# A change to a kernel

A Trainium2 kernel in raw Bass. Each change is traced through the code before it is run; then its result is given, and at the end why.

## The inputs

From the reference program:

~~~python
D_MODEL = 1024
BATCH = 1
SEQ = 512
DEPTH = 2
CHUNK = 64
Q_BLOCK = 128
DSA_Q_BLOCK = 64
ROPE_THETA = 10000.0
HEAD_DIM = 64
LN_EPS = 1e-5
DIFF_HEADS = 4
DIFF_V_DIM = 2 * HEAD_DIM
DSA_HEADS = 8
IDX_HEADS = 4
DSA_TOPK_MAX = 256
IDX_W_SCALE = (IDX_HEADS * HEAD_DIM) ** -0.5
FOX_HEADS = 8
N_BRANCH = 3
BRANCH_WIDTH = 512
N_EXPERTS = 32
N_GROUPS = 4
EXPERTS_PER_GROUP = N_EXPERTS // N_GROUPS
TOP_K = 2
D_EXPERT = 512
MOE_BLOCK = 128
DEEPNORM_ALPHA = (2 * DEPTH) ** 0.25
DEEPNORM_BETA = (8 * DEPTH) ** -0.25
DIFF_QK_WIDTH = DIFF_HEADS * 2 * HEAD_DIM
DIFF_V_WIDTH = DIFF_HEADS * DIFF_V_DIM
DSA_WIDTH = DSA_HEADS * HEAD_DIM
IDX_Q_WIDTH = IDX_HEADS * HEAD_DIM
FOX_WIDTH = FOX_HEADS * HEAD_DIM
IN_SPLITS = (DIFF_QK_WIDTH, DIFF_QK_WIDTH, DIFF_V_WIDTH,
             DSA_WIDTH, DSA_WIDTH, DSA_WIDTH,
             IDX_Q_WIDTH, HEAD_DIM, IDX_HEADS,
             FOX_WIDTH, FOX_WIDTH, FOX_WIDTH, FOX_HEADS,
             N_BRANCH * D_MODEL)
def setup_inputs(seed: int = 0) -> dict:
    key = jax.random.key(seed)
    ks = jax.random.split(key, 20)
    def nrm(k, shape, scale):
        return jax.random.normal(k, shape, jnp.float32) * scale
    x = nrm(ks[0], (BATCH, SEQ, D_MODEL), 1.0)
    offset = jax.random.randint(ks[1], (BATCH, 1), 0, SEQ, dtype=jnp.int32)
    positions = offset + jnp.arange(SEQ, dtype=jnp.int32)[None, :]
    return {
        'x': x,
        'positions': positions,
        'ln_in_g': 1.0 + nrm(ks[2], (D_MODEL,), 0.02),
        'ln_in_b': nrm(ks[3], (D_MODEL,), 0.02),
        'w_in': nrm(ks[4], (DEPTH, D_MODEL, IN_WIDTH), D_MODEL ** -0.5),
        'b_forget': 3.0 + nrm(ks[5], (DEPTH, FOX_HEADS), 0.5),
        'diff_lam': nrm(ks[6], (DEPTH, 4, HEAD_DIM), 0.1),
        'diff_norm_g': 1.0 + nrm(ks[7], (DEPTH, DIFF_V_DIM), 0.02),
        'w_br': nrm(ks[8], (DEPTH, N_BRANCH, BRANCH_WIDTH, D_MODEL),
                    BRANCH_WIDTH ** -0.5 * DEEPNORM_BETA),
        'w_o': nrm(ks[9], (DEPTH, D_MODEL, D_MODEL), D_MODEL ** -0.5 * DEEPNORM_BETA),
        'ln1_g': 1.0 + nrm(ks[10], (DEPTH, D_MODEL), 0.02),
        'ln1_b': nrm(ks[11], (DEPTH, D_MODEL), 0.02),
        'w_router': nrm(ks[12], (D_MODEL, N_EXPERTS), D_MODEL ** -0.5),
        'b_router': nrm(ks[13], (N_EXPERTS,), 0.01),
        'w_gate': nrm(ks[14], (DEPTH, N_EXPERTS, D_MODEL, D_EXPERT), D_MODEL ** -0.5),
        'w_up': nrm(ks[15], (DEPTH, N_EXPERTS, D_MODEL, D_EXPERT), D_MODEL ** -0.5),
        'w_down': nrm(ks[16], (DEPTH, N_EXPERTS, D_EXPERT, D_MODEL),
                      D_EXPERT ** -0.5 * DEEPNORM_BETA),
        'ln2_g': 1.0 + nrm(ks[17], (DEPTH, D_MODEL), 0.02),
        'ln2_b': nrm(ks[18], (DEPTH, D_MODEL), 0.02),
    }
def setup_inputs(seed=0):
    import zlib
    import numpy as np
    out = dict(_drawn_inputs(seed))
    spreads = {}
    factors = {'diff_norm_g': 3.552}
    for name, (base, spread) in spreads.items():
        noise = np.random.default_rng([zlib.crc32(name.encode()), seed]).standard_normal(out[name].shape)
        drawn = base * np.exp(spread * noise) if base else spread * noise
        out[name] = __import__('jax').numpy.asarray(drawn.astype(out[name].dtype))
    for name, factor in factors.items():
        out[name] = (out[name] * factor).astype(out[name].dtype)
    return out
~~~

## The kernel

This version passes the check below. Parts that the changes do not touch are left out, as marked.

~~~python
import math
from contextlib import ExitStack
import numpy as np
import concourse.bass as bass
from concourse import mybir
ALU = mybir.AluOpType
ACT = mybir.ActivationFunctionType
AX = mybir.AxisListType
F32 = mybir.dt.float32
BF16 = mybir.dt.bfloat16
I32 = mybir.dt.int32
F32R = mybir.dt.float32r
U32 = mybir.dt.uint32
P = 128
T = 512
NT = T // P
D = 1024
KD = D // P
DEPTH = 2
assert DEPTH == 2
HD = 64
# ... lines 22 to 35 left out
IDX_H = 4
W_IN = 8012
COL = dict(dq=0, dk=512, dv=1024, sq=1536, sk=2048, sv=2560, iq=3072, ik=3328, iw=3392,
           fq=3396, fk=3908, fv=4420, ff=4932, g=4940)
BRANCHES = ("f", "d", "s")
# ... lines 41 to 50 left out
NTURN = NEXP // EPT
# ... lines 52 to 70 left out
    def __init__(self, book, name, sem, turns=NTURN):
        self.book, self.sem, self.turns = book, sem, turns
# ... lines 73 to 75 left out
        book.live[name] = self.n
    def tick(self, key=None, by=1):
        s = self.book.scope
        self.n[s] += by
        if key is not None:
            self.marks[key] = (s, self.n[s])
        return by
# ... lines 83 to 96 left out
    def at(self, key, l=0, i=NTURN - 1):
        s, n = self.marks.get(key, ("pre", 0))
        return self.value(s, n, l, i)
# ... lines 100 to 105 left out
        self.totals, self.marks, self.live, self.where, self.scope = {}, {}, {}, {}, "pre"
# ... lines 107 to 114 left out
        self.read = read
def trunk(nc, book, ins, out):
# ... lines 117 to 122 left out
    with ExitStack() as ctx:
        def sb(name, shape, dt=F32):
            return ctx.enter_context(nc.sbuf_tensor(name, shape, dt))
        def signal(name, turns=NTURN):
            return Signal(book, name, ctx.enter_context(nc.semaphore(name)), turns)
        ps = ctx.enter_context(nc.psum_tensor("ps", [P, 8, 512], F32))
        bank = [Bank(book, b, ps[:, b, :], ctx.enter_context(nc.semaphore(f"bank{b}_full")),
                     ctx.enter_context(nc.semaphore(f"bank{b}_read"))) for b in range(8)]
# ... lines 131 to 139 left out
        ring = sb("ring", [P, RING, PIECE])
# ... lines 141 to 159 left out
        br = sb("br", [P, NEXP])
        b_f = sb("b_f", [P, 1])
# ... lines 162 to 164 left out
        iw = sb("iw", [P, NT, IDX_H])
# ... lines 166 to 176 left out
        iqT = scr[:, 6144:7168].rearrange("p (b t) -> p b t", t=T)
        ikT = scr[:, 7168:7680]
# ... lines 179 to 184 left out
        z_turned = [scr[:, 14336:14848], scr[:, 14848:15360]]
# ... lines 186 to 193 left out
        ffx, ffe = scr[0:8, 15360:15872], scr[0:8, 15872:16384]
# ... lines 195 to 213 left out
        iwT = scr[0:IDX_H, 5120:5632]
# ... lines 215 to 264 left out
        small_land = signal("small_land")
# ... lines 266 to 269 left out
        hi_ready = signal("hi_ready")
        lo_ready = signal("lo_ready")
# ... lines 272 to 276 left out
        moments_ready = signal("moments_ready")
        iwT_ready = signal("iwT_ready")
        rstd_ready = signal("rstd_ready")
        h_ready = signal("h_ready")
# ... lines 281 to 286 stand in the diff
        lam_exp = signal("lam_exp")
        cum_ready = signal("cum_ready")
        keep_ready = signal("keep_ready")
        max_ready = signal("max_ready")
# ... lines 291 to 331 left out
        pieces = ["idx"]
        for b in BRANCHES:
            pieces += [b + "q", b + "k", b + "v", b + "g0", b + "g1", b + "br"]
        pieces += ["wo0", "wo1"]
        in_slot = {name: n % MRING for n, name in enumerate(pieces)}
        slots = [ring[:, s, :] for s in range(RING)]
        slots += [xslot[:, 0, :], xslot[:, 1, :], scr[:, 0:PIECE], wslot[:, :], scr[:, PIECE:2 * PIECE],
# ... lines 339 to 352 stand in the diff
        def unit_part(part, name, q):
            k, c = raw_unit(name, q).shape[1:]
            return part[:, unit_no[name, q] % 2, 0:k * c].rearrange("p (k c) -> p k c", c=c)
        def wo_raw(half, k):
            return cols(in_slot[f"wo{half}"])[:, k, :]
        def wo_lo(half, k):
            return ring_r[:, in_slot[f"wo{half}"], k * 512:(k + 1) * 512]
# ... lines 360 to 365 left out
            return cols(in_slot[br + "br"], KB)[:, k, :]
        def wbr_hi(k):
            return spare_r[:, k * D:(k + 1) * D]
        def wbr_lo(br, k):
# ... lines 370 to 376 stand in the diff
                return ("g", name[0], 4 * int(name[2]) + q)
            return (name, q)
        def wait_unit_used(eng, name, q, l):
            key = unit_end(name, q)
            if key is None:
                eng.wait_ge(unit_used.sem, unit_used.at((name, q), l))
            else:
                b = book.where.get(key, 0)
                eng.wait_ge(bank[b].full.sem, bank[b].full.at(key, l))
        last_reader = {"wo0": ("m", NT - 1, 0), "wo1": ("m", NT - 1, 1)}
        for b in BRANCHES:
            last_reader[b + "br"] = ("br", b, KD - 1)
        PIECES = [(0, 0), (0, 1)] + [p_ for e in range(1, EPT - 1) for p_ in ((e, 0), (e, 1), (e - 1, 2))]
        PIECES += [(EPT - 2, 2)] + [(EPT - 1, m) for m in range(3)]
        piece_no = {p_: n for n, p_ in enumerate(PIECES)}
# ... lines 392 to 409 left out
        def half_rows(q):
            return slice(64 * q, 64 * q + 64)
        with nc.Block() as block:
            def over_load(sp, one, j, b):
# ... lines 414 to 416 left out
                for s, w in enumerate((w_gate, w_up, w_down)):
                    src = w[one, bass.ds(e, 1)].rearrange("o q p c -> p (o q c)")
                    sp.dma_start(ring[:, s, :], src).then_inc(over_w.sem, over_w.tick(by=16))
# ... lines 420 to 439 left out
                book.scope = "tail"
                eng.reg_add(blocks_before[eng.engine], blocks_before[eng.engine], n_over)
            @block.sync
            def _(sp):
# ... lines 444 to 452 stand in the diff
                    sp.dma_start(turns[half_rows(q), :].bitcast(I32), positions[0, two(q)].partition_broadcast(64)).then_inc(
                        pos_land.sem, pos_land.tick("all", 16))
                sp.dma_start(cf[:, :], c_f32).then_inc(cf_land.sem, cf_land.tick("all", 16))
                for t in range(NT):
                    sp.dma_start(h[:, t, :], x[0, tok(t), :]).then_inc(x_land[t].sem, x_land[t].tick("x", 16))
                for src, dst in ((ln_in_g, ln_params["ln0"][0]), (ln_in_b, ln_params["ln0"][1])):
                    sp.dma_start(dst, src.partition_broadcast(P)).then_inc(ln0_land.sem, ln0_land.tick("ln0", 16))
                index_weights(slice(0, 1), "idx pre")
                for src, dst in ((c_bf16, cb[:, :]),
                                 (w_router.rearrange("(k p) e -> p k e", p=P), wr[:, :].rearrange("p (k e) -> p k e", e=NEXP)),
                                 (b_router.partition_broadcast(P), br[:, :])):
                    sp.dma_start(dst, src).then_inc(const_land.sem, const_land.tick("all", 16))
                count_blocks(sp)
                with sp.Fori(0, DEPTH) as l:
                    book.scope = "layer"
                    one = bass.ds(l, 1)
                    def multiplied(key, i=NTURN - 1):
                        b = book.where.get(key, 0)
                        sp.wait_ge(bank[b].full.sem, bank[b].full.at(key, l, i))
                        alone(sp)
                    def released(name):
                        if name in last_reader:
                            multiplied(last_reader[name])
                        else:
                            sp.wait_ge(lo_ready.sem, lo_ready.at((name, 3), l))
                            alone(sp)
                    for n, name in enumerate(pieces):
                        if name == "idx":
                            continue
                        s = in_slot[name]
                        if n == MRING:
                            sp.wait_ge(h_ready.sem, h_ready.start(l))
                            alone(sp)
                            for src, dst in (
                                    (b_forget[one, :].rearrange("o c -> c o"), b_f[FFT:FFT + 8, :]),
                                    (diff_lam[one].rearrange("o a d -> (o a d)").partition_broadcast(P),
                                     lamv[:, :, :].rearrange("p a d -> p (a d)")),
                                    (c_lam[one, :].rearrange("o c -> (o c)").partition_broadcast(P), laminit[:, :]),
                                    (diff_norm_g[one, :].rearrange("o c -> (o c)").partition_broadcast(P), norm_g[:, :])):
                                sp.dma_start(dst, src).then_inc(small_land.sem, small_land.tick("all", 16))
                        if n >= MRING:
                            released(pieces[n - MRING])
                        if name[1:] == "br":
                            parts = [(w_br[one, WBR[name[0]]].rearrange("o (k p) c -> p (o k) c", p=P), cols(s, KB))]
                        elif name[:2] == "wo":
                            c = int(name[2]) * BW
                            parts = [(w_o[one, :, c:c + BW].rearrange("o (k p) c -> p (o k) c", p=P), cols(s))]
# ... lines 500 to 502 left out
                        for src, dst in parts:
                            sp.dma_start(dst, src).then_inc(land[s].sem, land[s].tick(name, 16))
                    def expert_piece(n, key, cuts=1):
                        e, m = PIECES[n]
                        s, e = expert_slot(e, m), slice(e, e + 1)
                        src = (w_gate, w_up, w_down)[m][one, e].rearrange("o q p c -> p (o q c)")
                        for q in range(cuts):
                            part = slice(q * PIECE // cuts, (q + 1) * PIECE // cuts)
                            sp.dma_start(slots[s][:, part], src[:, part]).then_inc(land[s].sem, land[s].tick(key, 16))
# ... lines 512 to 514 left out
                    for n in range(XRING):
# ... lines 516 to 522 left out
                        elif s == H_SLOT:
                            multiplied("router")
                            sp.wait_ge(rows_written.sem, rows_written.at("all", l))
# ... lines 526 to 539 left out
                    for q in range(4):
                        cut = slice(q * UNIT, (q + 1) * UNIT)
                        for w, s in ((w_gate, gate_s), (w_up, up_s)):
                            sp.dma_start(s[:, cut], w[one, last].rearrange("o q p c -> p (o q c)")[:, cut]).then_inc(
                                last_gu[q].sem, last_gu[q].tick("gu", 16))
                    used(piece_ahead(3 * EPT - 1))
                    for q in range(4):
                        cut = slice(q * UNIT, (q + 1) * UNIT)
                        sp.dma_start(down_s[:, cut], w_down[one, last].rearrange("o q p c -> p (o q c)")[:, cut]).then_inc(
                            last_down[q].sem, last_down[q].tick("down", 16))
                    used(LN_LAST)
                    for src, dst in zip((ln2_g, ln2_b), ln_params["ln2"]):
                        sp.dma_start(dst, src[one, :].rearrange("o c -> (o c)").partition_broadcast(P)).then_inc(
# ... lines 553 to 579 left out
            def _(pe):
                mm = nc.tensor.matmul
                turn = {"pj": 0}
                def free(b, l=0, i=0):
                    pe.wait_ge(bank[b].read, bank[b].full.now(l, i))
                def filled(ins, b, key):
                    book.where[key] = b
                    ins.then_inc(bank[b].full.sem, bank[b].full.tick(key))
                def in_sbuf(b, key, l=0, i=NTURN - 1):
                    pe.wait_ge(bank[b].read, bank[b].full.at(key, l, i))
# ... lines 590 to 607 left out
                def split_product(out, a, b, first, last):
                    mm(out, a[0], b[1], start=first, stop=False)
                    mm(out, a[1], b[0], start=False, stop=False)
                    return mm(out, a[0], b[0], start=False, stop=last)
                def unit(name, q, l):
                    pe.wait_ge(lo_ready.sem, lo_ready.start(l) if unit_no[name, q] < 2 else lo_ready.at((name, q), l))
                    parts = [unit_part(part, name, q) for part in (w_hi, w_lo)]
                    return lambda k, c=slice(None): [part[:, k, c] for part in parts]
                def hT(k, c=slice(None)):
                    return hT_hi[:, k, c], hT_lo[:, k, c]
                def project(key, l, name, q, b=None):
                    if b is None:
                        b = turn["pj"] % 4
                        turn["pj"] += 1
                    w = unit(name, q, l)
                    free(b, l)
                    for k in range(KD):
                        ins = split_product(bank[b].t, w(k), hT(k), k == 0, k == KD - 1)
                    filled(ins, b, key)
                def projected(keys, l, name, first=0):
                    for n, key in enumerate(keys):
# ... lines 629 to 644 stand in the diff
                            alone(pe)
                            free(6, l)
                            alone(pe)
                            for u in range(NT):
                                ins = nc.tensor.transpose(bank[6].t[:, u * IDX_H:(u + 1) * IDX_H], iwT[:, tok(u)],
                                                          ident[0:IDX_H, 0:IDX_H])
                            filled(ins, 6, "iw")
                        for hd in range(IDX_H):
                            free(hd, l)
                            rows = slice(HD * (hd % 2), HD * (hd % 2) + HD)
                            ins = mm(bank[hd].t[:, 0:width(t)], iqT[rows, hd // 2, tok(t)],
                                     ikT[rows, 0:width(t)], start=True, stop=True)
                            filled(ins, hd, ("logit", t, hd))
                    turn["pj"] = 0
                def queries_keys_values(br, l):
                    for what in "qk":
                        name = br + what
                        projected([(name, n) for n in range(KB)], l, name, int(name == "fq"))
# ... lines 663 to 677 left out
                def attention(br, l):
                    if br == "f":
                        pe.wait_ge(cum_ready.sem, cum_ready.at("cum", l))
                    else:
                        pe.wait_ge(roped.sem, roped.at((br + "k", KB - 1), l))
# ... lines 683 to 749 left out
                        filled(nc.tensor.transpose(bank[b].t[:, 0:P], onorm[n % 2], ident), b, ("on", n))
# ... lines 751 to 964 left out
                pe.wait_ge(cf_land.sem, cf_land.at("all"))
                transpose_h("ln0")
                pe.wait_ge(const_land.sem, const_land.at("all"))
                for b in range(4, 8):
                    pe.sem_inc(bank[b].full.sem, bank[b].full.tick())
                    pe.sem_inc(bank[b].read, 1)
                pe.sem_inc(over_y.sem, over_y.tick())
                count_blocks(pe)
                with pe.Fori(0, DEPTH) as l:
                    book.scope = "layer"
                    for b in range(4):
                        pe.wait_ge(bank[b].read, bank[b].full.now(l))
# ... lines 977 to 988 left out
                    for b in range(8):
                        pe.wait_ge(bank[b].read, bank[b].full.now(l))
# ... lines 991 to 998 left out
            def _(act):
                rope_n = [0]
                split = [0]
                def filled(b, key, l=0, i=NTURN - 1):
                    act.wait_ge(bank[b].full.sem, bank[b].full.at(key, l, i))
                def in_sbuf(b, key, l=0, i=NTURN - 1):
                    act.wait_ge(bank[b].read, bank[b].full.at(key, l, i))
                def copy(dst, b, src, scale=1.0):
                    nc.scalar.activation(dst, src, ACT.Copy, scale=scale).then_inc(bank[b].read, 1)
                def take_hT(key, l=0, tiles=range(NT)):
                    for t in tiles:
                        for half in range(2):
                            b = h_bank(key, t, half)
                            filled(b, (key, t, half), l)
                            nc.scalar.activation(hT_hi[:, 4 * half:4 * half + 4, tok(t)], bank[b].t.rearrange(
                                "p (k c) -> p k c", c=P), ACT.Copy).then_inc(hT_hi_ready.sem,
                                                                            hT_hi_ready.tick((key, t, half)))
                def split_to(last, l):
                    while split[0] <= unit_no[last]:
                        name, q = units[split[0]]
                        s = in_slot[name]
                        act.wait_ge(land[s].sem, land[s].start(l) if name == "idx" else land[s].at(name, l))
                        if split[0] >= 2:
                            wait_unit_used(act, *units[split[0] - 2], l)
                        nc.scalar.activation(unit_part(w_hi, name, q), raw_unit(name, q), ACT.Copy).then_inc(
                            hi_ready.sem, hi_ready.tick((name, q)))
                        split[0] += 1
                def split_first(when, l=0):
                    s = in_slot["idx"]
                    for q in range(2):
                        act.wait_ge(land[s].sem, land[s].at("idx " + when, l))
                        nc.scalar.activation(unit_part(w_hi, "idx", q), raw_unit("idx", q), ACT.Copy).then_inc(
                            hi_ready.sem, hi_ready.tick((when, q)))
                def take_z(key, l, scale=1.0, after=None):
                    r = rope_n[0]
                    rope_n[0] += 1
                    b = book.where.get(key, 0)
                    filled(b, key, l)
                    if r >= 2:
                        act.wait_ge(roped.sem, roped.at(("n", r - 2), l))
                    nc.scalar.activation(z[r % 2], bank[b].t, ACT.Copy, scale=scale).then_inc(
                        z_ready.sem, z_ready.tick(r))
                    for p0 in range(0, P, 32):
# ... lines 1042 to 1047 stand in the diff
                    copy(dst, b, bank[b].t, sc)
                def exponents(l):
                    act.wait_ge(lam_prod.sem, lam_prod.at("lam", l))
                    nc.scalar.activation(lamw[:, 4:6], lamw[:, 2:4], ACT.Exp).then_inc(lam_exp.sem, lam_exp.tick("lam"))
# ... lines 1052 to 1056 left out
                def take_projections(br, l):
                    if br != "f":
                        for c in (KD - 2, KD - 1):
                            before = BRANCHES[BRANCHES.index(br) - 1]
                            in_sbuf(c % 4, ("br", before, c), l)
                    for what in "qk":
                        for n in range(KB):
                            key = (br + what, n)
                            split_to(units[unit_no[key] + 2], l)
# ... lines 1066 to 1081 left out
                def round_branch_weight(br, k, l):
                    s = in_slot[br + "br"]
                    act.wait_ge(land[s].sem, land[s].at(br + "br", l))
                    nc.scalar.activation(wbr_hi(k), wbr_raw(br, k), ACT.Copy).then_inc(
                        wbr_rounded.sem, wbr_rounded.tick((br, k)))
                def round_heads(br, m, b):
                    nc.scalar.activation(oT_hi[:, m // NT, tok(tile_of(m))], bank[b].t[:, 0:P], ACT.Copy).then_inc(
                        o_rounded.sem, o_rounded.tick((br, m)))
                def attention(br, l):
                    first = unit_no[br + "g0", 0]
                    for n in range(NSTEP + 4):
                        if n < NSTEP:
# ... lines 1094 to 1098 left out
                            for j in range(2):
                                b = 2 * (n % 2) + j
                                nc.scalar.activation(pbuf[:, n % 2, j, 0:W], bank[b].t[:, 0:W], ACT.Exp,
                                                     bias=neg_max[n % 2][:, j:j + 1],
                                                     accum_out=psum_row[n % 2][:, j:j + 1]).then_inc(bank[b].read, 1)
# ... lines 1104 to 1140 left out
                def output_parts(l):
                    def round_weight(half, k):
                        name = f"wo{half}"
                        act.wait_ge(land[in_slot[name]].sem, land[in_slot[name]].at(name, l))
                        nc.scalar.activation(wo_hi(half, k), wo_raw(half, k), ACT.Copy).then_inc(
                            wo_rounded.sem, wo_rounded.tick((half, k)))
                    round_weight(0, 0)
                    for c in range(KD):
                        act.wait_ge(y_summed.sem, y_summed.at(c, l))
                        nc.scalar.activation(y_hi[:, c, :], y_sum, ACT.Copy).then_inc(
                            y_rounded.sem, y_rounded.tick(c))
                        if c + 1 < KD:
# ... lines 1153 to 1159 left out
                for table, angle in ((cos, angle_c), (sin, angle_s)):
                    for q in range(2):
                        for g in range(2):
                            ins = nc.scalar.activation(table[half_rows(g), two(q)], angle[half_rows(q), :], ACT.Sin)
                ins.then_inc(act_seq.sem, act_seq.tick("trig"))
                count_blocks(act)
                with act.Fori(0, DEPTH) as l:
                    book.scope = "layer"
# ... lines 1168 to 1177 stand in the diff
                        for hd in range(IDX_H):
                            filled(hd, ("logit", t, hd), l)
                            if m >= 2:
                                act.wait_ge(dve_seq.sem, dve_seq.at(("weighed", m - 2), l))
                            nc.scalar.activation(relu[m % 2][:, 0:width(t)], bank[hd].t[:, 0:width(t)],
                                                 ACT.Relu).then_inc(bank[hd].read, 1)
# ... lines 1184 to 1189 left out
                    for t in range(NT):
# ... lines 1191 to 1195 left out
                        if t == NT - 2:
# ... lines 1197 to 1200 left out
                            nc.scalar.activation(aff[:, 0:NT - 1, :], bank[6].t[:, 0:(NT - 1) * NEXP].rearrange(
                                "p (t e) -> p t e", e=NEXP), ACT.Sigmoid).then_inc(bank[6].read, 1)
# ... lines 1203 to 1240 left out
            def _(dve):
# ... lines 1242 to 1246 left out
                def filled(b, key, l=0, i=NTURN - 1):
                    dve.wait_ge(bank[b].full.sem, bank[b].full.at(key, l, i))
                def in_sbuf(b, key, l=0, i=NTURN - 1):
                    dve.wait_ge(bank[b].read, bank[b].full.at(key, l, i))
                def split_to(last, l):
                    while split[0] <= unit_no[last]:
                        name, q = units[split[0]]
                        dve.wait_ge(hi_ready.sem, hi_ready.at((name, q), l))
                        V.tensor_tensor(unit_part(w_lo, name, q), raw_unit(name, q),
                                        unit_part(w_hi, name, q).bitcast(F32), ALU.subtract).then_inc(
                            lo_ready.sem, lo_ready.tick((name, q)))
                        split[0] += 1
                def take_hT(key, t, l):
                    for half in range(2):
                        b = h_bank(key, t, half)
                        dst = slice(4 * half, 4 * half + 4), tok(t)
                        dve.wait_ge(hT_hi_ready.sem, hT_hi_ready.at((key, t, half), l))
                        V.tensor_tensor(hT_lo[:, dst[0], dst[1]], bank[b].t.rearrange("p (k c) -> p k c", c=P),
                                        hT_hi[:, dst[0], dst[1]].bitcast(F32), ALU.subtract).then_inc(bank[b].read, 1)
                def split_first(when, l=0):
                    for q in range(2):
                        dve.wait_ge(hi_ready.sem, hi_ready.at((when, q), l))
                        V.tensor_tensor(unit_part(w_lo, "idx", q), raw_unit("idx", q),
                                        unit_part(w_hi, "idx", q).bitcast(F32), ALU.subtract).then_inc(
                            lo_ready.sem, lo_ready.tick((when, q)))
# ... lines 1272 to 1274 left out
                def moments_done(key, t, l):
# ... lines 1276 to 1280 left out
                    V.tensor_scalar(lameps[:, t:t + 1], moments[:, t, 1:2], EPS, None, ALU.add).then_inc(
                        moments_ready.sem, moments_ready.tick((key, t)))
                def normalise(key, t, l):
# ... lines 1284 to 1286 left out
                    if key == "ln2":
                        for half in range(2):
                            b, cut = c_bank(t, half), slice(half * 512, (half + 1) * 512)
                            V.scalar_tensor_tensor(h[:, t, cut], bank[b].t, moments[:, t, 0:1], ln_params[key][0][:, cut],
                                                   ALU.subtract, ALU.mult).then_inc(bank[b].read, 1)
# ... lines 1292 to 1297 left out
                    V.scalar_tensor_tensor(h[:, t, :], h[:, t, :], rstd[:, t:t + 1], ln_params[key][1],
                                           ALU.mult, ALU.add).then_inc(h_ready.sem, h_ready.tick((key, t)))
# ... lines 1300 to 1333 left out
                                if t == NT + 2:
                                    split_first("next", l)
                                take_hT("ln2", t - 3, l)
                def rope(r, key, src_key, dst, l):
# ... lines 1338 to 1344 stand in the diff
                    dve.wait_ge(roped.sem, roped.now(l))
                def index_scores(l):
                    m = 0
                    for t in range(1, NT):
                        W = width(t)
                        for hd in range(IDX_H):
                            in_sbuf(hd, ("logit", t, hd), l)
                            w1 = iw[:, t, hd:hd + 1]
                            if hd == 0:
                                ins = V.tensor_scalar(score[t], relu[m % 2][:, 0:W], w1, None, ALU.mult)
                            else:
                                ins = V.scalar_tensor_tensor(score[t], relu[m % 2][:, 0:W], w1, score[t], ALU.mult,
                                                             ALU.add)
                            link(ins, l, key=("weighed", m))
# ... lines 1359 to 1365 stand in the diff
                    dve.wait_ge(ffl_ready.sem, ffl_ready.at("ffl", l))
                    link(V.scalar_tensor_tensor(ffx, ffx, 0.0, ffe, ALU.min, ALU.subtract), l)
                    link(V.memset(c_parts, 0.0), l)
                    link(V.tensor_tensor_scan(cT, zeros[0:8, 0:1].to_broadcast([8, T]), ffx, 0.0, ALU.add, ALU.add), l)
# ... lines 1370 to 1394 left out
                def attention(br, l):
# ... lines 1396 to 1403 left out
                    def normalise(n):
# ... lines 1405 to 1411 left out
                        if br == "d":
                            link(V.tensor_tensor(rcl[n % 2], r[:, 1:2], neg_lam, ALU.mult), l)
                            link(V.tensor_scalar(pb[1], pb[1], rcl[n % 2], None, ALU.mult), l)
                            V.scalar_tensor_tensor(pb[0], pb[0], r[:, 0:1], pb[1], ALU.mult, ALU.add).then_inc(
# ... lines 1416 to 1420 left out
                    def take_probs(n):
# ... lines 1422 to 1425 left out
                        V.tensor_copy(ptb[:, n % 2, 512:512 + W], bank[5].t[:, 0:W]).then_inc(bank[5].read, 1)
                    def head_norm(n):
# ... lines 1428 to 1430 left out
                        V.scalar_tensor_tensor(onorm[n % 2], bank[b].t[:, 0:P], rms[n % 2], norm_g[:, :], ALU.mult,
                                               ALU.mult).then_inc(bank[b].read, 1)
                    def low_heads(m):
# ... lines 1434 to 1436 left out
                        V.tensor_tensor(oT_lo[:, at[0], at[1]], bank[b].t[:, 0:P], oT_hi[:, at[0], at[1]].bitcast(F32),
                                        ALU.subtract).then_inc(bank[b].read, 1)
# ... lines 1439 to 1458 left out
                def last_sum(br, l):
# ... lines 1460 to 1467 left out
                    for c in range(KD):
# ... lines 1469 to 1471 left out
                        V.tensor_tensor(last_prod, gate[:, c, :], bank[b].t, ALU.mult).then_inc(bank[b].read, 1)
# ... lines 1473 to 1476 left out
                        V.tensor_tensor(y_sum, yT[:, c, :], last_prod, ALU.add).then_inc(
# ... lines 1478 to 1483 left out
                def gated_sum(br, l):
                    first = unit_no[br + "g0", 0]
                    for c in range(KD):
# ... lines 1487 to 1491 left out
                        dst = yT[:, c, :] if br == BRANCHES[0] else prod
                        V.tensor_tensor(dst, gate[:, c, :], bank[b].t, ALU.mult).then_inc(bank[b].read, 1)
                        in_sbuf(b, ("br", br, c), l)
                        if br != BRANCHES[0]:
                            V.tensor_tensor(yT[:, c, :], yT[:, c, :], prod, ALU.add).then_inc(
# ... lines 1497 to 1500 left out
                def mixer_half(t, half, l):
                    filled(4 + t, ("m", t, half), l)
                    hh = h[:, t, half * 512:(half + 1) * 512]
                    V.scalar_tensor_tensor(hh, hh, ALPHA, bank[4 + t].t, ALU.mult, ALU.add).then_inc(
                        bank[4 + t].read, 1)
                    in_sbuf(4 + t, ("m", t, half), l)
                def route(l):
# ... lines 1508 to 1511 left out
                    def choose(a, b):
# ... lines 1513 to 1544 left out
                        V.tensor_tensor(both[:, a:b], hot[:, 0, a:b], hot[:, 1, a:b], ALU.add).then_inc(
# ... lines 1546 to 1561 left out
                    V.tensor_scalar(ovc, bank[5].t[:, P:P + NEXP], -0.5 - 0.5 * C, 1.0 / C, ALU.add, ALU.mult).then_inc(
# ... lines 1563 to 1567 left out
                    V.scalar_tensor_tensor(first_idx, bank[4].t[:, 0:1], half_less, first_empty, ALU.add, ALU.add).then_inc(
# ... lines 1569 to 1614 left out
                def indices(l):
# ... lines 1616 to 1619 left out
                    V.scalar_tensor_tensor(y_at, at, half_less, empty, ALU.add, ALU.add).then_inc(bank[5].read, 1)
                    in_sbuf(5, "places", l)
                    V.tensor_tensor(x_idx, y_at, second, ALU.add).then_inc(index_ready.sem, index_ready.tick("x"))
# ... lines 1623 to 1632 left out
                dve.wait_ge(act_seq.sem, act_seq.at("trig"))
                dve.wait_ge(const_land.sem, const_land.at("all"))
                dve.wait_ge(pool_seq.sem, pool_seq.at("zeros"))
                count_blocks(dve)
# ... lines 1637 to 1653 stand in the diff
                    in_sbuf(6, "iw", l)
                    index_scores(l)
                    for m in range(12):
                        split_to(units[unit_no["fq", 2] + m], l)
                        if m == 0:
                            dve.wait_ge(small_land.sem, small_land.at("all", l))
                            pairs = lamv[:, :, :].rearrange("p (a b) d -> p a b d", b=2)
                            link(V.tensor_tensor(pairs[:, :, 0, :], pairs[:, :, 0, :], pairs[:, :, 1, :], ALU.mult), l)
                            V.tensor_reduce(lamw[:, 2:4], pairs[:, :, 0, :], AX.X, ALU.add).then_inc(
# ... lines 1663 to 1669 left out
                    for br_ in BRANCHES:
                        if br_ != "f":
                            for what, dst in (("q", qT), ("k", kT)):
# ... lines 1673 to 1687 left out
                    def rows(e, i=0):
                        n = e % 2
                        filled(n, ("x", e), l, i)
                        V.tensor_copy(xT[n], bank[n].t.rearrange("p (k c) -> p k c", c=C)).then_inc(bank[n].read, 1)
# ... lines 1692 to 1694 left out
                    with dve.Fori(0, NTURN) as i:
                        book.scope = "pair"
                        def hidden(e):
# ... lines 1698 to 1700 left out
                            V.tensor_tensor(hid[n], act_g[n], bank[b].t[C:2 * C, :], ALU.mult).then_inc(bank[b].read, 1)
# ... lines 1702 to 1734 left out
            def _(pool):
# ... lines 1736 to 1748 left out
                def over_column(now, idx, j, step, b):
                    G.tensor_copy(now, idx[:, bass.ds(j + NEXP, 1)]).then_inc(over_col.sem, over_col.tick())
# ... lines 1751 to 1772 left out
                pool.wait_ge(pos_land.sem, pos_land.at("all"))
                alone(pool)
                angle(G.tensor_copy(angle_s, turns.bitcast(I32)))
                pool.wait_ge(cf_land.sem, cf_land.at("all"))
# ... lines 1777 to 1791 left out
                pool.wait_ge(const_land.sem, const_land.at("all"))
                alone(pool)
                count_blocks(pool)
                with pool.Fori(0, DEPTH) as l:
                    book.scope = "layer"
                    for n in range(NSTEP):
                        pool.wait_ge(ssq_ready.sem, ssq_ready.at(n, l))
                        alone(pool)
                        G.tensor_scalar(rms_t[n % 2], ssq[n % 2], 1.0 / P, EPS, ALU.mult, ALU.add).then_inc(
# ... lines 1801 to 1810 left out
                    for t in range(NT):
# ... lines 1812 to 1814 left out
                        pool.dma_start(h_rows.rearrange("(t a) c -> t (a c)", a=2)[tok(t), :], h[:, t, :]).then_inc(
                            rows_written.sem, rows_written.tick("all", 16))
                    pool.wait_ge(rows_written.sem, rows_written.at("all", l))
                    alone(pool)
                    pool.wait_ge(bank[4].read, bank[4].full.at("first", l))
# ... lines 1820 to 1824 left out
                    with pool.Fori(0, NTURN) as i:
# ... lines 1826 to 1831 left out
                        def store(e):
                            n = e % 2
                            pool.wait_ge(bank[6 + n].read, bank[6 + n].full.at(("y", e), l, i))
# ... lines 1835 to 1898 left out
    book = Book()
# ... lines 1900 to 1909 left out
~~~

## The check

Each version is built for the chip and then run in the instruction-level simulator with its race detector on. The run must end, and the outputs must be finite and agree with the reference within bounds. A version can fail by a data race, a semaphore race, a deadlock, NaN or inf, wrong values, a read of memory that it has not written, or a refusal by the build. The simulator fills memory that was never written with NaN and refuses most reads of bytes that still belong to an earlier tile.

## Change 1, to the kernel above

~~~diff
--- before.py
+++ after.py
@@ -281,6 +281,7 @@
         angle_ready = signal("angle_ready")
         roped = signal("roped")
         z_ready = signal("z_ready")
+        keys_turned = signal("keys_turned")
         ffe_ready = signal("ffe_ready")
         ffl_ready = signal("ffl_ready")
         lam_prod = signal("lam_prod")
@@ -339,14 +340,15 @@
                   scr[:, 2 * PIECE:3 * PIECE], h.rearrange("p t d -> p (t d)"), spare[:, :]]
         def cols(slot, k0=KD):
             return slots[slot].rearrange("p (k c) -> p k c", k=k0)
-        IDX_W, IWT, FFT = 424, 32, 64
+        IDX_W, KEY_W, IWT, FFT = 360, 104, 64, 96
         idx_cols = ring[:, in_slot["idx"], 0:KD * IDX_W].rearrange("p (k c) -> p k c", c=IDX_W)
-        units = [(name, q) for name in pieces if name[1:] != "br" and name[:2] != "wo" for q in range(4)]
+        units = [(name, q) for name in pieces if name[1:] != "br" and name[:2] != "wo"
+                 for q in range(3 if name == "idx" else 4)]
         unit_no = {unit: n for n, unit in enumerate(units)}
         def raw_unit(name, q):
             w = cols(in_slot[name])
             if name == "idx":
-                return idx_cols[:, :, q * P:(q + 1) * P] if q < 3 else idx_cols[:, :, 352:IDX_W]
+                return idx_cols[:, :, (q - 1) * P:q * P] if q else idx_cols[:, :, 2 * P:IDX_W]
             if name[1:] == "v":
                 return w[:, 2 * q:2 * q + 2, :]
             return w[:, :, q * P:(q + 1) * P]
@@ -370,7 +372,7 @@
             return ring_r[:, in_slot[br + "br"], k * D:(k + 1) * D]
         def unit_end(name, q):
             if name == "idx":
-                return ("iq0", "iq1", "ik", "iwff")[q]
+                return ("ik", "iq0", "iq1")[q]
             if name[1:] == "v" and q < 3:
                 return None
             if name[1] == "g":
@@ -444,9 +446,8 @@
                 book.scope = "pre"
                 def index_weights(one, key):
                     s = in_slot["idx"]
-                    for src, dst in ((w_in[one, :, COL["iq"]:COL["iw"]], idx_cols[:, :, 0:320]),
-                                     (w_in[one, :, COL["ik"]:COL["iw"] + 32], idx_cols[:, :, 320:416]),
-                                     (w_in[one, :, COL["ff"]:COL["ff"] + 8], idx_cols[:, :, 416:424])):
+                    for src, dst in ((w_in[one, :, COL["iq"]:COL["iw"] + 32], idx_cols[:, :, 0:352]),
+                                     (w_in[one, :, COL["ff"]:COL["ff"] + 8], idx_cols[:, :, 352:IDX_W])):
                         sp.dma_start(dst, src.rearrange("o (k p) c -> p (o k) c", p=P)).then_inc(
                             land[s].sem, land[s].tick(key, 16))
                 for q in range(2):
@@ -629,16 +630,17 @@
                         if n >= first:
                             project(key, l, name, n)
                 def index_logits(l):
-                    projected(["iq0", "iq1", "ik"], l, "idx")
-                    w = unit("idx", 3, l)
+                    w = unit("idx", 0, l)
                     b = turn["pj"] % 4
                     turn["pj"] += 1
                     free(b, l)
                     for k in range(KD):
-                        ins = split_product(bank[b].t[0:IDX_W - 352, :], w(k), hT(k), k == 0, k == KD - 1)
-                    filled(ins, b, "iwff")
+                        ins = split_product(bank[b].t[0:KEY_W, :], w(k), hT(k), k == 0, k == KD - 1)
+                    filled(ins, b, "ik")
+                    for q, key in ((1, "iq0"), (2, "iq1")):
+                        project(key, l, "idx", q)
                     project(("fq", 0), l, "fq", 0, 4)
-                    pe.wait_ge(roped.sem, roped.at("ik", l))
+                    pe.wait_ge(roped.sem, roped.at("iq1", l))
                     for t in range(1, NT):
                         if t == 2:
                             pe.wait_ge(iwT_ready.sem, iwT_ready.at("iwT", l))
@@ -1042,6 +1044,18 @@
                         ins = nc.scalar.activation(z_turned[r % 2][p0:p0 + 32, :], bank[b].t[p0 ^ 32:(p0 ^ 32) + 32, :],
                                                    ACT.Copy, scale=scale)
                     ins.then_inc(bank[b].read, 1)
+                def take_keys(l):
+                    r = rope_n[0]
+                    rope_n[0] += 1
+                    b = book.where.get("ik", 0)
+                    filled(b, "ik", l)
+                    for g in range(2):
+                        ins = nc.scalar.activation(z[r % 2][half_rows(g), :], bank[b].t[half_rows(0), :], ACT.Copy)
+                    ins.then_inc(z_ready.sem, z_ready.tick(r))
+                    for p0 in range(0, P, 32):
+                        at = (p0 % HD) ^ 32
+                        ins = nc.scalar.activation(z_turned[r % 2][p0:p0 + 32, :], bank[b].t[at:at + 32, :], ACT.Copy)
+                    ins.then_inc(keys_turned.sem, keys_turned.tick("ik"))
                 def plain(key, dst, l, sc):
                     b = book.where.get(key, 0)
                     filled(b, key, l)
@@ -1168,10 +1182,11 @@
                     rope_n[0] = 0
                     act.wait_ge(h_ready.sem, h_ready.start(l))
                     split[0] = 2
-                    for n, key in enumerate(("iq0", "iq1", "ik")):
-                        split_to(("idx", min(n + 2, 3)), l)
+                    split_to(units[2], l)
+                    take_keys(l)
+                    for n, key in enumerate(("iq0", "iq1")):
+                        split_to(units[n + 3], l)
                         take_z(key, l)
-                    split_to(("fq", 1), l)
                     plain(("fq", 0), qT[:, 0, :], l, SCALE)
                     m = 0
                     for t in range(1, NT):
@@ -1338,7 +1353,10 @@
                     zb = book.where.get(src_key, 0)
                     dve.wait_ge(z_ready.sem, z_ready.at(r, l))
                     V.tensor_tensor(r1, z[r % 2], cos, ALU.mult).then_inc(dve_seq.sem, dve_seq.tick())
-                    in_sbuf(zb, src_key, l)
+                    if key == "ik":
+                        dve.wait_ge(keys_turned.sem, keys_turned.at("ik", l))
+                    else:
+                        in_sbuf(zb, src_key, l)
                     link(V.tensor_tensor(r2, z_turned[r % 2], sin, ALU.mult), l)
                     V.tensor_tensor(dst, r1, r2, ALU.add).then_inc(roped.sem, roped.tick(("n", r)))
                     roped.marks[key] = roped.marks[("n", r)]
@@ -1359,7 +1377,7 @@
                             m += 1
                         link(V.tensor_tensor(score[t][:, t * P:W], score[t][:, t * P:W], chunk_mask, ALU.add), l)
                 def forget_parts(l):
-                    in_sbuf(book.where.get("iwff", 0), "iwff", l)
+                    in_sbuf(book.where.get("ik", 0), "ik", l)
                     V.scalar_tensor_tensor(ffe, ffx, -1.0, ffx, ALU.mult, ALU.min).then_inc(
                         ffe_ready.sem, ffe_ready.tick("ffe"))
                 def forget_sums(l):
@@ -1637,17 +1655,16 @@
                 with dve.Fori(0, DEPTH) as l:
                     book.scope = "layer"
                     split[0] = 2
-                    for r, (key, dst) in enumerate((("iq0", iqT[:, 0, :]), ("iq1", iqT[:, 1, :]), ("ik", ikT))):
+                    b_iw = book.where.get("ik", 0)
+                    for r, (key, dst) in enumerate((("ik", ikT), ("iq0", iqT[:, 0, :]), ("iq1", iqT[:, 1, :]))):
                         split_to(units[r + 2], l)
                         rope(r, key, key, dst, l)
-                    split_to(("fq", 1), l)
-                    b_iw = book.where.get("iwff", 0)
-                    filled(b_iw, "iwff", l)
-                    V.tensor_scalar(iwT, bank[b_iw].t[IWT:IWT + IDX_H, :], (IDX_H * HD) ** -0.5, None,
-                                    ALU.mult).then_inc(iwT_ready.sem, iwT_ready.tick("iwT"))
-                    dve.wait_ge(small_land.sem, small_land.at("all", l))
-                    V.tensor_scalar(ffx, bank[b_iw].t[FFT:FFT + 8, :], b_f[FFT:FFT + 8, 0:1], None, ALU.add).then_inc(
-                        bank[b_iw].read, 1)
+                        if key == "iq0":
+                            V.tensor_scalar(iwT, bank[b_iw].t[IWT:IWT + IDX_H, :], (IDX_H * HD) ** -0.5, None,
+                                            ALU.mult).then_inc(iwT_ready.sem, iwT_ready.tick("iwT"))
+                            dve.wait_ge(small_land.sem, small_land.at("all", l))
+                            V.tensor_scalar(ffx, bank[b_iw].t[FFT:FFT + 8, :], b_f[FFT:FFT + 8, 0:1], None,
+                                            ALU.add).then_inc(bank[b_iw].read, 1)
                     filled(6, "iw", l)
                     V.tensor_copy(iw[:, :, :], bank[6].t[:, 0:NT * IDX_H].rearrange("p (t c) -> p t c", c=IDX_H)).then_inc(
                         bank[6].read, 1)
~~~

### Trace

1. Hunks in order.
 - Semaphore `keys_turned` is added.
 - The constants become `IDX_W, KEY_W, IWT, FFT = 360, 104, 64, 96`. `units` gives "idx" three entries, and `raw_unit` puts the 104-wide key part at q 0 and the iq halves at q 1 and 2.
 - `unit_end` maps ("idx", 0..2) to ik, iq0, iq1.
 - `index_weights` issues two DMAs into `idx_cols` instead of three.
 - PE fills one bank with 104 rows under key "ik", then iq0 and iq1, and waits for `roped` "iq1".
 - ACT gains `take_keys` (`z`, `z_turned`, `z_ready`, `keys_turned`), and its `split_to` calls change.
 - DVE `rope` waits on `keys_turned` for "ik". `forget_parts` waits on bank "ik". The layer body ropes in the new order and writes `iwT` and `ffx` after iq0.

2. Columns. `COL["iq"]` to `COL["iw"] + 32` is 3072..3424, 352 columns: iq at 0..255, ik at 256..319, iw at 320..323, then 28 columns of fq. The ff columns go to 352..359. Unit 0 is 256..359, so its output rows are ik 0..63, iw 64..67, ff 96..103. That agrees with `IWT` 64, `FFT` 96 and `KEY_W` 104. Every byte of the part is loaded. 8 × 360 = 2880 elements per partition, less than the 3392 used before, so the slot holds it. The `b_f` DMA writes `b_f[FFT:FFT + 8]`, now rows 96..103 of a [P, 1] tensor, and the `ffx` read uses the same name. Layout closes.

3. Do the duplicated key rows come out right? `z[half_rows(g)]` takes bank rows 0..63 twice. In the turned loop p0 = 0, 32, 64, 96 gives `at` = 32, 0, 32, 0, which is `p0 ^ 32` of a doubled key. Source and destination start at multiples of 32. ACT may read PSUM. Values agree with the former double load, and rows 104..127 of the bank are never read.

4. Banks. `turn["pj"]` gives ik bank 0, iq0 bank 1, iq1 bank 2, and fq0 takes bank 4. Bank 0 gets one full tick and one read increment, on the `ffx` operation. Can PE refill bank 0 for `("logit", 1, 0)` while ACT still reads it? PE's `free(0, l)` needs that increment. DVE reaches it only after `rope` waited on `keys_turned.at("ik", l)`, put on ACT's last read. ACT's earlier copies precede it in strict FIFO. The same wait puts DVE's reads of rows 64..67 and 96..103 after ACT's, so no bank collision arises there. It also implies the bank was full, so dropping `filled(b_iw, ...)` loses nothing.

5. Deadlock? PE "ik" needs units already split ahead. ACT splits unit 2 after "ik" is full, takes the keys, splits unit 3 (fq 0) after "iq0" is full, and takes iq0. It then splits unit 4 (fq 1) after "iq1" is full and takes iq1. PE's iq1 needs only unit 2, which ACT and DVE split before either touches the keys. DVE now waits for `small_land` before roping iq1. SP issues those DMAs at `n == MRING` after `h_ready.start(l)` and ahead of any `released` call, so no cycle closes. PE waits on "iq1", the last rope in DVE order.

6. `z` reuse: r = 0 is the keys, r = 1 is iq0, r = 2 waits for `("n", 0)`. ACT's first use in a layer stands behind `h_ready.start(l)`. Closed. `iwT` and `ffx` are now written before the iq1 rope. Whether `r1` or `r2` share their columns is in omitted lines, so that point stays open.

7. Every user of the unit count must follow the loss of ("idx", 3). The relative uses (`units[unit_no[key] + 2]`, `units[unit_no["fq", 2] + m]`) follow. `unit_part` alternates on `unit_no % 2`, and `wait_unit_used` looks two entries back, so the parity shift is consistent.
 One literal remains on SP, in `released`: `sp.wait_ge(lo_ready.sem, lo_ready.at((name, 3), l))`. At n = MRING it is called with `pieces[0]`, "idx", which is not in `last_reader`. So the key sought is ("idx", 3).

8. Who ticks ("idx", 3) on `lo_ready`? DVE `split_to` ticks `(name, q)` over `units`, now only ("idx", 2) for idx in the layer. `split_first` ticks `(when, q)`. Nobody does. `at` then runs `self.marks.get(key, ("pre", 0))`: no error, but the count zero of the prelude. The body of `value` is left out, but from count 0 in "pre" it can hardly yield anything but a threshold already satisfied. The wait holds nothing back.

9. Consequence in layer 0. `in_slot` is `n % MRING`, so piece MRING lands in the slot of "idx". SP issues pieces 1 to MRING − 1, waits for `h_ready.start(0)`, issues the small DMAs, passes the empty wait, and starts `sp.dma_start(dst, src)` into that slot. ACT also starts after `h_ready.start(0)`. Its `split_to(units[2], l)` waits for PE's 24 matmuls of "ik", then reads `raw_unit("idx", 2)`, columns 128..255 of `idx_cols` in that slot. DVE reads the same bytes for `w_lo`.
 Does another edge order these reads before the write? The piece's write carries only `h_ready` and the empty wait. `alone(sp)` is unseen, but no printed SP line names progress of unit 2. The other direction is missing too: ACT waits for `land[s].start(l)`, the earlier load. The 512 or more columns of the new piece cover the bytes read. An unordered DMA write against ACT and DVE reads of SBUF is a data race, in layer 0 and again in layer 1.

10. Would another fault come first? ACT's wait on `land[s].start(l)` is for increments it already observed in `split_first`, so the new piece's increments do not decide it. Wrong q weights could follow if the DMA lands early, but the race detector meets the unordered pair first. No operand in the diff looks illegal for its engine.

11. Weighing: layout, banks, the new semaphore and the split order hold. The stale `(name, 3)` removes the only guard on the index slot's reuse, silently and on every schedule. The forecast is a data race on the ring slot between SP's load of piece MRING and the split of ("idx", 2). Wrong values would be its second face.

Verdict before the run: it fails with a data race (chance of passing: 5 in 100).

### Result

The version failed with a data race.

~~~text
RaceCondition: Single-core race (core 0)
WRITE(ring) without proper synchronization with prior op READ(ring) which is DVE instruction #31, but this WRITE is only synchronized with DVE instructions through #28. The current op is SDMA packets on HWDGE queue of SP (qSPDynamicHW) engines 0,1,2,3,4,5,6,7,8,9,10,11,12,13,14,15 (#20 on engine 0).
Prior Instruction I-9443 : DVE TensorTensor wait:S[hi_ready]>=1 out=[dt.float32r@w_lo_set:[[2048, 128], [1, 832]]] in=[dt.float32@ring_set+256:[[16384, 128], [360, 8], [1, 104]], dt.float32@w_hi_set:[[2048, 128], [1, 832]]] op=AluOpType.subtract  update:S[lo_ready]++1
Current Instruction I-114 :  SP DMACopy out=[dt.float32@ring_set:[[16384, 128], [512, 8], [1, 512]], R64[SP_bcreg0_lo:SP_bcreg0_hi]] in=[dt.float32@in_w_in_set:R[SP_tmp_112][[8012, 128], [1025536, 8], [1, 512]], R64[SP_bcreg0_lo:SP_bcreg0_hi]] queue=qSPDynamicHW mode=Copy oob_is_err=True cce_op=AluOpType.bypass single_packet=False ant_dge_precooked=True  update:S[land0]+=16
~~~

## Trying a fix

Steps 7 to 9 found it: `(name, 3)` has no mark for "idx", so I-114's write to `ring` is unguarded. DVE #31 (I-9443, columns 256..359) is `split_first`'s earlier read of ("idx", 0), behind the same missing edge; DVE is covered only through #28.

~~~diff
--- before.py
+++ after.py
@@ -476,5 +476,6 @@
                             multiplied(last_reader[name])
                         else:
-                            sp.wait_ge(lo_ready.sem, lo_ready.at((name, 3), l))
+                            last_unit = [u for u in units if u[0] == name][-1]
+                            sp.wait_ge(lo_ready.sem, lo_ready.at(last_unit, l))
                             alone(sp)
                     for n, name in enumerate(pieces):
~~~

For "idx" the wait now counts DVE's subtraction of ("idx", 2), which follows DVE's reads of units 0 and 1 and ACT's reads through `hi_ready`; other names still give q 3. The small DMAs stay ahead of it, so no cycle appears. What remains is risk in left-out lines: another literal 3 near the reload of the index weights or in `split_first`'s surroundings, or `scr` columns of `r1` and `r2` shared with `iwT`. That risk looks moderate. Chance of passing: 83 in 100.

The patched version passed the check.

The run confirms that waiting on the last idx unit closes the race and that this check finds no second fault behind it, so the risks the forecast placed in left-out lines did not show here; the patched version was not run on a chip. The patch cures the fault, since the slot is now refilled only after its last split. It gives up no part of the change, and no printed line shows another place to mend.

## Why change 1 failed

A write must be ordered after the earlier reads of the same bytes; that rule comes from the message. Before the change, ("idx", 3) existed and was the last idx unit DVE split, so the same line guarded the slot. The Trainium skill's architecture overview calls unsynchronised access to the same memory a real hazard, so a chip could split overwritten weights (not run).

The trace in hindsight. The forecast was right. Steps 7 and 8 decided it. One detail missed the reported pair: step 11 forecasts the race between SP's load "and the split of ("idx", 2)", while the message names the earlier prelude split of unit 0. The ("idx", 2) read lacked the same guard. Step 8 rested on the left-out body of `value`, and step 9 on the unseen `alone(sp)`; the message's "only synchronized with DVE instructions through #28" shows that neither ordered the write after the reported read. The patched version's pass supports steps 2 to 5 on layout, banks and deadlock, and settles step 6's open doubt on `r1` and `r2` for this check.

To carry over. When a change alters how many units a name has, search every engine for literal unit indices used as semaphore keys. A lookup with a default of zero turns a stale key into a wait that holds nothing, and the slot's reuse then has no guard unless another edge orders it.
